# A change to a kernel

A Trainium2 kernel in raw Bass. Each change is traced through the code before it is run; then its result is given, and at the end why.

## The inputs

From the reference program:

~~~python
D_MODEL = 1024
BATCH = 1
SEQ = 512
DEPTH = 2
N_MEM = 256
EPS = 1e-6
MLA_HEADS = 8
MLA_Q_RANK = 384
MLA_KV_RANK = 256
MLA_NOPE = 64
MLA_ROPE = 32
MLA_V = 64
ROPE_BASE = 10000.0
Q_BLOCK = 128
HG_HEADS = 4
HG_KEY = 128
HG_VAL = 128
HG_CHUNK = 64
HG_KW = HG_HEADS * HG_KEY
HG_VW = HG_HEADS * HG_VAL
GM_GROUPS = 4
GM_GROUP_CH = 128
GM_CHUNK = 128
GM_WIDTH = GM_GROUPS * GM_GROUP_CH
X_HEADS = 4
X_HEAD_DIM = D_MODEL // X_HEADS
D_FF = -(-8 * D_MODEL // (3 * 256)) * 256
IN_SIZES = (MLA_Q_RANK, MLA_KV_RANK, MLA_ROPE,
            HG_KW, HG_KW, HG_VW, HG_VW,
            2 * GM_WIDTH,
            3 * D_MODEL)
IN_WIDTH = sum(IN_SIZES)
kernel_name = "hybrid_mla_hgrn2_gmlp_block"
_drawn_inputs = setup_inputs
def setup_inputs(seed: int = 0) -> dict:
    key = jax.random.key(seed)
    ks = iter(jax.random.split(key, 40))
    f32 = jnp.float32
    def w(shape, fan_in):
        return jax.random.normal(next(ks), shape, f32) * fan_in ** -0.5
    def gain(shape):
        return 1.0 + 0.05 * jax.random.normal(next(ks), shape, f32)
    L = DEPTH
    x = jax.random.normal(next(ks), (BATCH, SEQ, D_MODEL), f32)
    mem = jax.random.normal(next(ks), (BATCH, N_MEM, D_MODEL), f32)
    offset = jax.random.randint(next(ks), (BATCH, 1), 0, 1024, dtype=jnp.int32)
    positions = offset + jnp.arange(SEQ, dtype=jnp.int32)[None, :]
    return {
        "x": x, "mem": mem, "positions": positions,
        "mix_norm": gain((L, D_MODEL)),
        "w_in": w((L, D_MODEL, IN_WIDTH), D_MODEL),
        "mla_q_norm": gain((L, MLA_Q_RANK)),
        "mla_w_uq": w((L, MLA_Q_RANK, MLA_HEADS * (MLA_NOPE + MLA_ROPE)), MLA_Q_RANK),
        "mla_kv_norm": gain((L, MLA_KV_RANK)),
        "mla_w_ukv": w((L, MLA_KV_RANK, MLA_HEADS * (MLA_NOPE + MLA_V)), MLA_KV_RANK),
        "hg_lower_bounds": 0.5 * jax.random.normal(next(ks), (L, HG_KW), f32),
        "hg_head_norm": gain((L, HG_VAL)),
        "gm_ln_g": gain((L, GM_WIDTH)),
        "gm_ln_b": 0.02 * jax.random.normal(next(ks), (L, GM_WIDTH), f32),
        "gm_w_s": w((L, GM_GROUPS, GM_CHUNK, GM_CHUNK), GM_CHUNK),
        "gm_b_s": 1.0 + 0.02 * jax.random.normal(next(ks), (L, GM_GROUPS, GM_CHUNK), f32),
        "w_branch_a": w((L, MLA_HEADS * MLA_V, D_MODEL), MLA_HEADS * MLA_V),
        "w_branch_b": w((L, HG_VW, D_MODEL), HG_VW),
        "w_branch_c": w((L, GM_WIDTH, D_MODEL), GM_WIDTH),
        "w_mix_out": w((L, D_MODEL, D_MODEL), D_MODEL),
        "xa_norm": gain((L, D_MODEL)),
        "mem_norm": gain((L, D_MODEL)),
        "xa_w_q": w((L, D_MODEL, D_MODEL), D_MODEL),
        "xa_w_kv": w((L, D_MODEL, 2 * D_MODEL), D_MODEL),
        "xa_w_o": w((L, D_MODEL, D_MODEL), D_MODEL),
        "ffn_norm": gain((L, D_MODEL)),
        "ffn_w_in": w((L, D_MODEL, 2 * D_FF), D_MODEL),
        "ffn_w_out": w((L, D_FF, D_MODEL), D_FF),
        "final_norm": gain((D_MODEL,)),
    }
def setup_inputs(seed=0):
    import zlib
    import numpy as np
    out = dict(_drawn_inputs(seed))
    spreads = {}
    factors = {'mla_q_norm': 8.0,
     'mla_kv_norm': 6.441,
     'hg_lower_bounds': 12.187,
     'gm_ln_g': 3.35,
     'gm_ln_b': 8.0,
     'gm_b_s': 6.175,
     'xa_norm': 8.0,
     'mem_norm': 5.479}
    for name, (base, spread) in spreads.items():
        noise = np.random.default_rng([zlib.crc32(name.encode()), seed]).standard_normal(out[name].shape)
        drawn = base * np.exp(spread * noise) if base else spread * noise
        out[name] = __import__('jax').numpy.asarray(drawn.astype(out[name].dtype))
    for name, factor in factors.items():
        out[name] = (out[name] * factor).astype(out[name].dtype)
    return out
~~~

## The kernel

This version passes the check below. Parts that the changes do not touch are left out, as marked.

~~~python
from contextlib import ExitStack
import numpy as np
import concourse.bass as bass
from concourse import mybir
F32 = mybir.dt.float32
F32R = mybir.dt.float32r
BF16 = mybir.dt.bfloat16
I32 = mybir.dt.int32
ALU = mybir.AluOpType
ACT = mybir.ActivationFunctionType
AX = mybir.AxisListType
P = 128
DM, T, L, NM = 1024, 512, 2, 256
EPS = 1e-6
# ... lines 15 to 21 stand in the diff
FT = FF // P
O_CQ, O_CKV = 0, QR
# ... lines 24 to 35 left out
for _n, _k, _l in VECS:
    VROW[_n], VCUR[_n], VN[_n] = _r, _c, _k
# ... lines 38 to 48 stand in the diff
def constants():
    c = np.zeros((P, CCOLS), np.float32)
    i = np.arange(P)
    c[:, C_ID:C_ID + P] = np.eye(P)
    half = ROPE // 2
    c[:, C_TRI:C_TRI + P] = i[:, None] <= i[None, :]
# ... lines 55 to 69 stand in the diff
    return c
PART_OF = [(3,), (0, 1), (2,)]
# ... lines 72 to 74 left out
def key_blocks(blocks):
    return [(kb, [i for i in blocks if i >= kb]) for kb in range(max(blocks) + 1)]
# ... lines 77 to 94 stand in the diff
    for s in range(PARTS):
        now, f = (f[:3], f[3:]) if s < 4 else (f[:2], f[2:])
# ... lines 97 to 115 left out
UNITS = [s[1:] for s in PLAN if s[0] == "u"]
UNIT_AT = {s: n for n, s in enumerate(UNITS)}
NU = len(UNITS)
FO_KT = [8, 8, 6]
# ... lines 120 to 122 left out
NS, NR = 4, 3
LEFT_OUT = UNIT_AT[("y_b", 3)]
PLACE = [n + (n >= LEFT_OUT) for n in range(NU)]
# ... lines 126 to 152 left out
def build(nc, a, out, known):
    counted = {"mark": {}, "base": {}, "total": {}, "bank": {}, "last": {}}
    mark, base, total, bank_of, last_reader = (known.get(k, {}) for k in ("mark", "base", "total", "bank", "last"))
    phase = ["before"]
    count = {}
    with ExitStack() as ctx:
        sems = {}
        def sem(name):
            if name not in sems:
                sems[name] = ctx.enter_context(nc.semaphore(name))
            return sems[name]
        for e in ("tensor", "vector", "scalar", "gpsimd"):
            sem(e + "_done")
        def did(engine, *step):
            count[engine] = count.get(engine, 0) + 1
            counted["mark"][step] = (engine, phase[0], count[engine])
            return sem(engine + "_done"), 1
        def after(l, *step):
            engine, of, n = mark.get(step, ("tensor", "before", 1))
            s = sem(engine + "_done")
            if of == "before":
                return s, n
            b, t = base.get(engine, 1), total.get(engine, 1)
            if of == "after":
                return s, b + L * t + n
            if phase[0] == "after":
                return s, b + (L - 1) * t + n
            return s, l * t + (b + n)
        def own(l, engine):
            n = count.get(engine, 0)
            s = sem(engine + "_done")
            if phase[0] == "before":
                return s, n
            b, t = base.get(engine, 1), total.get(engine, 1)
            return (s, l * t + (b + n)) if phase[0] == "layer" else (s, b + L * t + n)
# ... lines 188 to 205 left out
        TILE = 2048
        start = (nc.sbuf_base + 31) // 32 * 32
        def at(name, tile, shape, dt=F32):
            return nc.alloc_sbuf_tensor_at(name, shape, dt, offset=start + int(tile * TILE))
        xT = at("xT", 0, [P, KT, T])
        hH = at("hH", 8, [P, KT, T], F32R)
        hL = at("hL", 16, [P, KT, T], F32R)
# ... lines 213 to 219 stand in the diff
        ident = at("ident", 51.75, [P, P])
        ones = at("ones", 52, [P, P])
# ... lines 222 to 224 left out
        vecs = at("vecs", 53, [P, P])
        cur = at("cur", 53.25, [P, 80])
# ... lines 227 to 233 stand in the diff
        rmt = at("rmt", 53.5625 + 96 / TILE, [P, TT])
        gms = at("gms", 53.5, [P, 4, TT])
        B0 = 53.625
        acc = at("acc", B0, [P, 8, T])
        RA, RB, RC = B0 + 8, B0 + 16, B0 + 24
        gate = at("gate", RC, [P, 2, T])
# ... lines 240 to 246 left out
        W = RC + 8
        rh = at("rh", W + 24.75, [P, T])
        gv = at("gv", B0, [P, TT, T])
        gu = at("gu", B0 + 4, [P, 4, T])
        gwT = at("gwT", RB + 4, [P, 4, P])
        gsum = at("gsum", RB + 5, [P, T])
        gws = at("gws", RB + 6, [P, 4, P])
        gbs = at("gbs", RB + 7, [P, 4, P])
        gcH = at("gcH", RA, [P, 4, T], F32R)
        gcL = at("gcL", RA + 4, [P, 4, T], F32R)
        hkq = at("hkq", W, [P, 2, 2, T])
# ... lines 258 to 276 stand in the diff
        cqH = at("cqH", W + 6, [P, 3, T], F32R)
        cqL = at("cqL", W + 9, [P, 3, T], F32R)
# ... lines 279 to 296 left out
        mt = at("mt", W + 16, [P, 2, DM])
# ... lines 298 to 305 left out
        xqH = at("xqH", RA, [P, KT, T], F32R)
        xqL = at("xqL", RC, [P, KT, T], F32R)
        xoH = at("xoH", W, [P, KT, T], F32R)
        xoL = at("xoL", RA, [P, KT, T], F32R)
        xp = at("xp", B0, [P, 2, 4, NM])
# ... lines 311 to 320 stand in the diff
        otok = at("otok", W, [P, TT, DM])
        PS = ctx.enter_context(nc.psum_tensor("PS", [P, 8, 512], F32))
        def bank(*step):
            return PS[:, bank_of.get(step, 0), :]
# ... lines 325 to 332 left out
        def source(l, name, j):
            def cols(w, lo, n, k0=0, kt=None):
                rows_ = w.shape[1] if kt is None else kt * P
# ... lines 336 to 434 left out
        def _(pe):
# ... lines 436 to 438 left out
            def take(l, step, reader, keep=False):
                b = 7 if keep else turn[0] % 7
                turn[0] += not keep
                if fresh[b]:
                    pe.wait_ge(*before(l, *last_reader.get(b, ("x0", 0))))
                elif readers[b]:
                    pe.wait_ge(*after(l, *readers[b]))
                fresh[b] = False
                readers[b] = reader
                counted["bank"][step] = b
                return PS[:, b, :]
# ... lines 450 to 465 left out
            def unit(l, name, j, begin=False):
# ... lines 467 to 548 left out
                elif name == "mix":
                    key = (lambda k: ("mg_lo", k)) if j == 0 else None
                    ins = product(take(l, me, ("ev", name, j)), tile(mgH), tile(mgL), key=key)
                elif name == "xk":
                    key = (lambda k: ("m_lo", k)) if j == 0 else None
                    ins = product(take(l, me, ("ev", name, j))[:, 0:NM], tile(mH), tile(mL), key=key)
# ... lines 555 to 565 left out
                elif name == "xo":
                    key = (lambda k: ("xo_lo", k)) if j == 0 else None
                    ins = in_two(tile(xoH), tile(xoL), key) if j < 2 else product(take(l, me, ("ev", name, j)), tile(xoH), tile(xoL), key=key)
                else:
# ... lines 570 to 573 left out
                    key = (lambda k: ("f_lo", k + sum(FO_KT[:third]))) if m_ == 0 else None
                    ins = product(fo_bank[0], tile(fH), tile(fL), first=(third == 0), last=(third == 2),
                                  key=key, k0=sum(FO_KT[:third]))
# ... lines 577 to 579 left out
            with pe.Fori(0, L) as l:
# ... lines 581 to 583 left out
                for step in PLAN:
# ... lines 585 to 612 left out
                    elif kind == "gm_sum":
                        o = take(l, ("gm_sum",), ("gb", 3))
                        pe.wait_ge(*after(l, "gwT", 3))
                        nc.tensor.matmul(o, ones[:], gwT[:].rearrange("p g t -> p (g t)"), start=True, stop=True).then_inc(*did("tensor", "gm_sum"))
                    elif kind == "gm_mix":
                        for g in range(4):
                            o = take(l, ("gm_mix", g), ("gm_b", g))
                            if g == 0:
                                pe.wait_ge(*after(l, "gm_n", TT - 1))
# ... lines 622 to 689 stand in the diff
                        o = take(l, ("hg_norm", h), ("o_t", h))
                        pe.wait_ge(*after(l, "o_n", h))
                        for i in range(TT):
                            ins = nc.tensor.transpose(o[:, i * P:(i + 1) * P], onrm[:, i * P:(i + 1) * P], ident[:])
                        ins.then_inc(*did("tensor", "hg_norm", h))
# ... lines 695 to 710 left out
                    elif kind == "mla_s":
                        s = step[1]
                        quad, blocks = part(s)
                        if s % 3 == 0:
                            ready = [("q_roped", quad), ("ev", "qn", 2 * quad + 1), ("ev", "kn", 2 * quad + 1)]
# ... lines 716 to 836 left out
        def _(act):
            starts("scalar")
            act.dma_start(ident[:], a["consts"][:, C_ID:C_ID + P]).then_inc(sem("ident_in"), 16)
# ... lines 840 to 842 left out
                act.dma_start(t, a["consts"][:, c0:c0 + t.shape[-1]]).then_inc(sem("tables_in"), 16)
# ... lines 844 to 864 left out
            def split(l, n):
                act.wait_ge(*raw_in(l, n))
                if PLACE[n] >= NS:
                    nm, j = UNITS[user(PLACE[n] - NS)]
# ... lines 869 to 884 left out
            with act.Fori(0, L) as l:
# ... lines 886 to 897 left out
                act.dma_start(gws[:], a["gm_w_s"][bass.ds(l, 1)].rearrange("o g t s -> t (o g) s")).then_inc(sem("gws_in"), 16)
                act.dma_start(gbs[:].rearrange("p g t -> p (g t)"),
                              a["gm_b_s"].rearrange("l g t -> l (g t)")[bass.ds(l, 1), :].broadcast_to([P, T]))\
# ... lines 901 to 907 stand in the diff
                        name, j = step[1:]
# ... lines 909 to 912 left out
                        if name == "gu":
                            act.wait_ge(*after(l, "sc", name, j))
                            nc.scalar.activation(gu[:, j, :], gu[:, j, :], ACT.Gelu).then_inc(*did("scalar", "ev", name, j))
# ... lines 916 to 941 left out
                        elif name in ("cq", "ckv"):
                            act.wait_ge(*after(l, "sc", name, j))
                            src = cq[j][:] if name == "cq" else ckv[:, j, :]
# ... lines 945 to 991 left out
                    elif kind == "lb":
                        act.wait_ge(*after(l, "lb_shift"))
                        nc.scalar.activation(lbw[:, 1, :], lbw[:, 0, :], ACT.Exp).then_inc(*did("scalar", "lb_exp"))
# ... lines 995 to 998 left out
                        act.wait_ge(*own(l, "scalar"))
# ... lines 1000 to 1008 stand in the diff
                        nc.scalar.activation(hk[:, h % 2, :], t3[:], ACT.Exp, scale=-1.0).then_inc(*did("scalar", "k_exp", h))
                        act.wait_ge(*after(l, "f_t", h))
                        nc.scalar.activation(t0[:], t2[:], ACT.Abs, bias=lbc[:, 3, h:h + 1]).then_inc(*did("scalar", "d_abs", h))
                        act.wait_ge(*own(l, "scalar"))
                        nc.scalar.activation(t0[:], t0[:], ACT.Exp, scale=-1.0).then_inc(*did("scalar", "d_exp", h))
                        act.wait_ge(*own(l, "scalar"))
                        nc.scalar.activation(t1[:], t0[:], ACT.Ln, bias=1.0).then_inc(*did("scalar", "d_ln", h))
                    elif kind == "gm_mean":
                        act.wait_ge(*after(l, "gm_mean"))
                        for i in range(TT):
                            nc.scalar.activation(gsum[:], gv[:, i, :], ACT.Square, bias=gms[:, 1, i:i + 1], accum_out=gms[:, 2, i:i + 1])\
                                .then_inc(*did("scalar", "gm_sq", i))
                            act.wait_ge(*own(l, "scalar"))
                        nc.scalar.activation(gms[:, 3, :], gms[:, 2, :], ACT.Sqrt, scale=1.0 / 512, bias=EPS).then_inc(*did("scalar", "gm_std"))
                    elif kind == "gm_mix":
# ... lines 1024 to 1047 stand in the diff
                        if h or half:
                            act.wait_ge(*after(l, "hg_state", *((h, 0) if half else (h - 1, 1))))
                        nc.scalar.activation(suft[:].rearrange("p i c -> p (i c)"), bank("hg_suft", h, half)[:, 0:2 * P], ACT.Copy)\
                            .then_inc(*did("scalar", "suft", h, half))
                    elif kind == "hg_out" and step[2] == 1:
                        h = step[1]
                        act.wait_ge(*after(l, "hg_out", h, 1))
# ... lines 1055 to 1082 left out
                    elif kind == "mla_s":
# ... lines 1084 to 1088 left out
                        for hh in range(4):
                            for c, i in enumerate(blocks):
                                r, x = slice(c * P, (c + i + 1) * P), hh * len(blocks) + c
                                nc.scalar.activation(mp[:, s % 2, hh, r], bank("mla_s", s, hh)[:, r], ACT.Exp,
                                                     scale=float(NOPE + ROPE) ** -0.5, bias=ssm[:, s % 2, 1, x:x + 1],
# ... lines 1094 to 1103 left out
                    elif kind == "mla_v":
                        s = step[1]
                        act.wait_ge(*after(l, "mla_v", s))
                        dst, src = heads_of(oaH, s), bank("mla_v", s)
# ... lines 1108 to 1117 left out
                    elif kind == "mem":
                        for k in range(KT):
                            act.wait_ge(*after(l, "m_t", k // 2))
                            nc.scalar.activation(mH[:, k, :], bank("m_t", k // 2)[:, (k % 2) * NM:(k % 2 + 1) * NM], ACT.Copy,
                                                 scale=col("mem_norm", k)).then_inc(*did("scalar", "m_hi", k))
# ... lines 1123 to 1153 left out
                act.wait_ge(*after(None, "ev", "fo", kt) if kt >= KT // 2 else (sem("mix_h_ready"), L * KT + kt + 1))
# ... lines 1155 to 1171 left out
        def _(dve):
# ... lines 1173 to 1212 left out
            def normed(l, me, dst, src, scale):
                V.tensor_tensor(dst, src, scale, ALU.mult).then_inc(*did("vector", *me))
            def low(l, dst, src, hi, waits, *step):
                dve.wait_ge(*after(l, *waits))
                V.tensor_tensor(dst, src, hi.bitcast(F32), ALU.subtract).then_inc(*did("vector", *step))
            def angle_op(k):
# ... lines 1219 to 1240 stand in the diff
                    V.tensor_tensor(weights_of(n, wL, NS, 1), weights_of(n, raw, NR, 1), weights_of(n, wH, NS, 1).bitcast(F32), ALU.subtract)
                V.tensor_tensor(weights_of(n, wL, NS), weights_of(n, raw, NR), weights_of(n, wH, NS).bitcast(F32), ALU.subtract)\
                    .then_inc(sem("weights_low"), 1)
            with dve.Fori(0, L) as l:
# ... lines 1245 to 1257 left out
                for step in READERS_PLAN:
# ... lines 1259 to 1266 left out
                    elif kind == "lb":
# ... lines 1268 to 1298 left out
                        for rnd, (src, dst) in enumerate(((lbw[:, 6], lbv[:, 2, :]), (lbv[:, 0, :], lbv[:, 1, :]))):
# ... lines 1300 to 1314 left out
                            V.tensor_tensor(dst, lbw[:, 2], lbw[:, 5], ALU.add).then_inc(*did("vector", "lb_log", rnd))
                        dve.wait_ge(*own(l, "vector"))
                        V.tensor_scalar(lbv[:, 3, :], lbv[:, 2, :], -1.0, None, ALU.mult).then_inc(*did("vector", "lb_neg"))
                        dve.wait_ge(*own(l, "vector"))
                        for q in range(4):
                            V.tensor_copy(lbc[:, q, :], lbv[:, q, bass.ds(l * 4, 4)]).then_inc(*did("vector", "lbc", q))
                    elif kind == "angle":
# ... lines 1322 to 1333 stand in the diff
                        for g in range(4):
                            V.tensor_tensor(gwT[:, g, :], bank("gm_ws")[:, g * P:(g + 1) * P], tri[:], ALU.mult)\
# ... lines 1336 to 1352 left out
                            V.scalar_tensor_tensor(out=gbs[:, g, :], in0=bank("gm_sum")[:, g * P:(g + 1) * P], scalar=col("gm_ln_b", g),
                                                   in1=gbs[:, g, :], op0=ALU.mult, op1=ALU.add).then_inc(*did("vector", "gb", g))
# ... lines 1355 to 1365 left out
                    elif kind == "f_1":
# ... lines 1367 to 1374 left out
                        V.tensor_scalar(t2[:], t2[:], lbc[:, 1, h:h + 1], None, ALU.add).then_inc(*did("vector", "f_t", h))
                    elif kind == "f_3":
                        h = step[1]
                        dve.wait_ge(*after(l, "k_exp", h))
                        V.tensor_scalar(hk[:, h % 2, :], hk[:, h % 2, :], lbc[:, 0, h:h + 1], None, ALU.mult).then_inc(*did("vector", "hk", h))
# ... lines 1380 to 1431 stand in the diff
                        dve.wait_ge(*after(l, "o_std", h))
                        V.reciprocal(osum, osum).then_inc(*did("vector", "o_r", h))
                        dve.wait_ge(*own(l, "vector"))
                        V.tensor_tensor(onrm[:].rearrange("p (i v) -> p i v", i=TT), bank("hg_out", h).rearrange("p (i v) -> p i v", i=TT),
                                        osum.rearrange("p (i o) -> p i o", o=1).broadcast_to([P, TT, P]), ALU.mult).then_inc(*did("vector", "o_n", h))
# ... lines 1437 to 1440 left out
                        V.scalar_tensor_tensor(out=onrm[:], in0=bank("hg_norm", h), scalar=col("hg_head_norm"), in1=hsg[:, h % 2, :],
                                               op0=ALU.mult, op1=ALU.mult).then_inc(*did("vector", "o_t", h))
# ... lines 1443 to 1457 left out
                    elif kind in ("kr_rot", "q_rot"):
                        if kind == "kr_rot":
                            src, dst, done = krt[:], kro[:], ("kr_roped",)
                        else:
                            src, dst, done = qt[:, step[1], :], qr[:, step[1], :], ("q_roped", step[1])
# ... lines 1463 to 1671 left out
~~~

## The check

Each version is built for the chip and then run in the instruction-level simulator with its race detector on. The run must end, and the outputs must be finite and agree with the reference within bounds. A version can fail by a data race, a semaphore race, a deadlock, NaN or inf, wrong values, a read of memory that it has not written, or a refusal by the build. The simulator fills memory that was never written with NaN and refuses most reads of bytes that still belong to an earlier tile.

## Change 1, to the kernel above

~~~diff
--- before.py
+++ after.py
@@ -15,7 +15,7 @@
 KT = DM // P
 TT = T // P
 QR, KVR, NOPE, ROPE, VD, HA = 384, 256, 64, 32, 64, 8
-HG, CH = 4, 64
+HG, CH = 4, 32
 NCH = T // CH
 XH, XD = 4, 256
 FF = 2816
@@ -38,11 +38,11 @@
     _r += _k * _l
     _c += _k
 VROWS, VCOLS = _r, _c
-LEVELS = [32, 16, 8, 4, 2, 1]
+LEVELS = [16, 8, 4, 2, 1]
 NL = len(LEVELS)
 CUM, SUF = NL, NL + 1
 C_ID, C_TRI, C_IDB, C_NEGB, C_SEG = 0, P, 2 * P, 5 * P // 2, 3 * P
-C_MASK = C_SEG + (NL + 2) * CH
+C_MASK = C_SEG
 C_FREQ = C_MASK + (NL + 1) * CH
 CCOLS = C_FREQ + 2
 TABLES = 4
@@ -55,15 +55,10 @@
     for c0, v in ((C_IDB, np.eye(P)), (C_NEGB, np.where(i[None, :] > i[:, None], NEG, 0.0))):
         halves = (v.astype(np.float32).view(np.uint32) >> 16).astype(np.uint16)
         c[:, c0:c0 + P // 2] = halves.view(np.float32)
-    s, t = i[:, None] % CH, np.arange(CH)[None, :]
+    ms, mt = i[:, None] % CH, np.arange(CH)[None, :]
     for n, h in enumerate(LEVELS):
-        same = s // (2 * h) == t // (2 * h)
-        up_s, up_t = (s // h) % 2 == 1, (t // h) % 2 == 1
-        c[:, C_SEG + n * CH:C_SEG + (n + 1) * CH] = same & ((up_t & up_s & (s <= t)) | (~up_t & ~up_s & (s > t)))
-        c[:, C_MASK + n * CH:C_MASK + (n + 1) * CH] = same & ~up_s & up_t
-    c[:, C_SEG + CUM * CH:C_SEG + (CUM + 1) * CH] = s <= t
-    c[:, C_SEG + SUF * CH:C_SEG + (SUF + 1) * CH] = s > t
-    c[:, C_MASK + NL * CH:C_MASK + (NL + 1) * CH] = s == t
+        c[:, C_MASK + n * CH:C_MASK + (n + 1) * CH] = (ms // (2 * h) == mt // (2 * h)) & ((ms // h) % 2 == 0) & ((mt // h) % 2 == 1)
+    c[:, C_MASK + NL * CH:C_MASK + (NL + 1) * CH] = ms == mt
     freq = (10000.0 ** (-np.arange(0, ROPE, 2) / ROPE)).astype(np.float32)
     c[:, C_FREQ] = freq[i % half]
     c[:, C_FREQ + 1] = np.where(i % ROPE < half, -1.0, 1.0)
@@ -77,18 +72,17 @@
 def plan():
     u = lambda name, j=0: ("u", name, j)
     p = [("lb",), u("gv", 0), u("gv", 1), ("sqs_last",), u("gv", 2), u("gv", 3), ("norm", "mix"), u("hf", 0), ("spread",), ("angle", 0), ("gm_mean",), ("gm_ws",)]
-    p += [u("gu", 0), ("f_1", 0), ("gm_var",), u("gu", 1), ("gm_sum",), ("f_2", 0), u("gu", 2), ("f_3", 0), ("angle", 1), u("gu", 3), ("f_4", 0), ("angle", 2)]
-    p += [("gm_mix",), u("hq", 0), ("angle", 3), u("hg", 0), u("hi", 0), ("angle", 4), u("hi", 1), u("hi", 2), ("sin",), ("hg_lf", 0), u("hi", 3), u("gate_c", 0), ("hg_exp", 0, 0)]
+    p += [u("gu", 0), ("f_1", 0), ("gm_var",), u("gu", 1), ("gm_sum",), ("f_2", 0), u("gu", 2), ("f_3", 0), u("gu", 3), ("hg_b", 0), ("gm_mix",), u("hq", 0)]
+    p += [("angle", 1), u("hg", 0), ("hg_m", 0), u("hi", 0), u("hi", 1), u("hi", 2), ("sin",), u("hi", 3)]
     for h in range(HG):
         n = h + 1
         more = n < HG
         nxt = [u("hf", n), u("hq", n), u("hg", n)] if more else [u("cq", 0), u("cq", 1), u("cq", 2)]
-        p += ([("hg_lf", h), u("gate_c", 2 * h), ("hg_out", h - 1, 1), ("hg_exp", h, 0), u("y_c", 2 * h), ("hg_rs", h - 1), nxt[0]] if h else
-              [nxt[0], u("y_c", 2 * h)])
-        p += [("hg_attn", h, 0), u("gate_c", 2 * h + 1), ("hg_state", h, 0)] + ([("f_1", n)] if more else [])
-        p += ([("hg_norm", h - 1)] if h else []) + [u("y_c", 2 * h + 1)] + ([("hg_ob", h - 1)] if h else []) + [("hg_exp", h, 1)]
-        p += [nxt[1], ("hg_out", h, 0)] + ([("f_2", n)] if more else []) + [("hg_attn", h, 1)] + ([("f_3", n), ("f_4", n)] if more else [])
-        p += [nxt[2], ("hg_state", h, 1)] + ([] if more else [u("gate_b", 0), ("hg_out", h, 1)])
+        p += [u("gate_c", 2 * h)] + ([("hg_out", h - 1, 1), ("hg_m", h), u("y_c", 2 * h), ("hg_rs", h - 1), nxt[0]] if h else [u("y_c", 2 * h), nxt[0]])
+        p += [("hg_attn", h, 0), u("gate_c", 2 * h + 1), ("hg_state", h, 0)] + ([("hg_norm", h - 1)] if h else []) + [("hg_attn", h, 1)]
+        p += ([("f_1", n)] if more else []) + [nxt[1], u("y_c", 2 * h + 1), ("hg_out", h, 0)]
+        p += ([("f_2", n)] if more else []) + ([("hg_ob", h - 1)] if h else []) + [nxt[2], ("hg_state", h, 1)]
+        p += [("f_3", n), ("hg_b", n)] if more else [u("gate_b", 0), ("hg_out", h, 1)]
     p += [("cq_split",), u("ckv", 0), ("norm_q",), ("hg_rs", HG - 1), u("ckv", 1), u("kr"), u("qr"), ("norm_kv",), ("hg_norm", HG - 1)]
     p += [("kr_rot",), u("qn", 0), ("rkv",), ("q_rot", 0), ("hg_ob", HG - 1), ("q_rot", 1), u("kn"), u("v"), u("qn", 1), u("gate_b", 1)]
     f = [x for h in range(8) for x in (u("y_b", h), u("gate_b", h + 2) if h < 6 else u("gate_a", h - 6))]
@@ -213,7 +207,6 @@
         raw = at("raw", 24, [P, NR, 1024])
         wH = at("wH", 30, [P, NS, 1024], F32R)
         wL = at("wL", 38, [P, NS, 1024], F32R)
-        segM = at("segM", 46, [P, (NL + 2) * CH], F32R)
         mask = at("mask", 48, [P, NL + 1, CH])
         cosT = at("cosT", 49.75, [P, T])
         sinT = at("sinT", 50.75, [P, T])
@@ -227,7 +220,7 @@
         lbv = at("lbv", 53.25 + 320 / TILE, [P, 4, L * 4])
         lbc = at("lbc", 53.25 + 448 / TILE, [P, 4, 4])
         smx = at("smx", 53.5, [P, 2, 4, 4])
-        eb = at("eb", 53.5625, [P, 2, 4])
+        eb = at("eb", 53.5 + 64 / TILE, [P, 2, 8])
         columns = at("columns", 53.5625 + 32 / TILE, [P, 16])
         rkt, mst, rft, freq = columns[:, 0:4], columns[:, 4:8], columns[:, 8:12], columns[:, 12:14]
         osum = rft
@@ -258,19 +251,19 @@
         hk, hq = hkq[:, :, 0, :], hkq[:, :, 1, :]
         hsg = at("hsg", W + 4, [P, 2, T])
         hvt = [at("hvt" + str(i), place, [P, HG * P]) for i, place in enumerate((W + 6, W + 7, RC + 6, RC + 7))]
-        hlf = at("hlf", W + 8, [P, NCH, 2, CH], F32R)
-        lfS = [at("lfS0", W + 10, [P, NCH // 2, P], F32R), at("lfS1", 47, [P, NCH // 2, P], F32R)]
+        gsums = at("gsums", 47, [P, T])
+        restart = at("restart", W + 18, [P, T])
         t0 = at("t0", W + 11, [P, T])
         t1 = at("t1", W + 12, [P, T])
         t2 = at("t2", W + 13, [P, T])
         t3 = at("t3", W + 14, [P, T])
-        dec = at("dec", W + 15, [P, NL + 2, 4, CH])
-        st = at("st", W + 19, [P, NCH, P])
+        dec = [at("dec" + str(i), place, [P, T]) for i, place in enumerate((W + 15, W + 16, W + 17, 46, W + 8, W + 9, W + 10))]
+        st = at("st", W + 19, [P, 8, P])
         suft = at("suft", W + 21, [P, 2, P])
-        attn = at("attn", W + 21.5, [P, 2, CH])
-        mprod = at("mprod", W + 23, [P, NL + 1, CH])
+        attn = at("attn", W + 21.5, [P, 2, 2, CH])
+        mprod = at("mprod", W + 23, [P, 2, NL + 1, CH])
         onrm = at("onrm", W + 22, [P, T])
-        qcum = at("qcum", RC + 2, [P, 2, 2, P])
+        qcum = at("qcum", W + 23.75, [P, 2, 2, P])
         obH = at("obH", RB, [P, 4, T], F32R)
         obL = at("obL", RB + 4, [P, 4, T], F32R)
         cq = [at("cq" + str(k), W + place, [P, T]) for k, place in enumerate((0, 1, 4))]
@@ -311,10 +304,9 @@
         xptH = at("xptH", B0 + 4, [P, 2, 2, T], F32R)
         fH = at("fH", B0, [P, FT, T], F32R)
         fL = at("fL", W, [P, FT, T], F32R)
-        seg = at("seg", W + 19, [P, (NL + 2) * CH])
         pos = at("pos", W + 22, [P, T], I32)
-        ang = at("ang", W + 23, [P, T])
-        red, kk = (at("red0", W + 15, [P, T]), at("red1", W + 16, [P, T])), at("turns", W + 21, [P, T])
+        ang = at("ang", RB, [P, T])
+        red, kk = at("red", RB + 1, [P, T]), at("turns", W + 21, [P, T])
         rows = at("rows", W, [P, P])
         lbw = at("lbw", W + 0.25, [P, 8, L * 4])
         xin = at("xin", RA, [P, TT, DM])
@@ -622,68 +614,56 @@
                             for i in range(TT):
                                 ins = nc.tensor.matmul(o[:, i * P:(i + 1) * P], gv[:, i, g * P:(g + 1) * P], gwT[:, g, :], start=True, stop=True)
                             ins.then_inc(*did("tensor", "gm_mix", g))
-                    elif kind == "hg_lf":
-                        h = step[1]
-                        pe.wait_ge(*after(l, "lfL", h))
-                        for half in range(2):
-                            o = take(l, ("hg_lf", h, half), ("lfS", h, half))
-                            for c in range(4):
-                                ins = nc.tensor.transpose(o[:, c * P:(c + 1) * P], hlf[:, 4 * half + c].rearrange("p two t -> p (two t)").bitcast(F32), ident[:])
-                            ins.then_inc(*did("tensor", "hg_lf", h, half))
-                    elif kind == "hg_exp":
-                        h, half = step[1:]
-                        pe.wait_ge(sem("tables_in"), 16 * TABLES)
-                        if half == 0:
-                            pe.wait_ge(*after(l, "lfS", h, 1))
-                        if h == 0 and half == 0:
-                            pe.wait_ge(*after(l, "segM"))
-                        for c in range(4):
-                            o = take(l, ("hg_exp", h, half, c), ("dec", h, half, c))
-                            nc.tensor.matmul(o, lfS[half][:, c, :], segM[:], start=True, stop=True).then_inc(*did("tensor", "hg_exp", h, half, c))
                     elif kind == "hg_attn":
                         h, half = step[1:]
                         o = take(l, ("hg_suft", h, half), ("suft", h, half))
-                        pe.wait_ge(*after(l, "dec_k", h, half))
+                        if half == 0:
+                            pe.wait_ge(*after(l, "dec_k", h))
                         for i in range(2):
-                            ins = nc.tensor.transpose(o[:, i * P:(i + 1) * P], dec[:, SUF, 2 * i:2 * i + 2, :].rearrange("p c t -> p (c t)"), ident[:])
+                            ins = nc.tensor.transpose(o[:, i * P:(i + 1) * P], dec[SUF][:, (2 * half + i) * P:(2 * half + i + 1) * P], ident[:])
                         ins.then_inc(*did("tensor", "hg_suft", h, half))
-                        pe.wait_ge(*after(l, "dec_all", h, half))
+                        if half == 0:
+                            pe.wait_ge(*after(l, "dec_all", h))
+                        o = take(l, ("hg_attn", h, half), ("attn_m", h, half))
                         for i in range(2):
-                            o = take(l, ("hg_attn", h, half, i), ("attn_m", h, half, i))
                             for n in range(NL + 1):
-                                for e in range(2):
-                                    c = 2 * i + e
-                                    tok = slice((4 * half + c) * CH, (4 * half + c + 1) * CH)
-                                    k_, q_ = (dec[:, n, c, :], dec[:, n, c, :]) if n < NL else (hk[:, h % 2, tok], hq[:, h % 2, tok])
-                                    ins = nc.tensor.matmul(o[e * CH:(e + 1) * CH, n * CH:(n + 1) * CH], k_, q_, start=True, stop=True)
-                            ins.then_inc(*did("tensor", "hg_attn", h, half, i))
+                                for c in range(4):
+                                    tok = slice(half * T // 2 + (4 * i + c) * CH, half * T // 2 + (4 * i + c + 1) * CH)
+                                    k_ = dec[n][:, tok] if n < NL - 1 else hk[:, h % 2, tok]
+                                    q_ = dec[n][:, tok] if n < NL else hq[:, h % 2, tok]
+                                    col0 = (i * (NL + 1) + n) * CH
+                                    ins = nc.tensor.matmul(o[c * CH:(c + 1) * CH, col0:col0 + CH], k_, q_, start=True, stop=True)
+                        ins.then_inc(*did("tensor", "hg_attn", h, half))
                     elif kind == "hg_state":
                         h, half = step[1:]
-                        o = [take(l, ("hg_state", h, half, q), ("st", h, half)) for q in range(2)]
+                        o = [take(l, ("hg_state", h, half, q), ("st", h, half)) for q in range(4)]
                         if h == half == 0:
                             pe.wait_ge(*after(l, "hi_ev", TT - 1))
                         pe.wait_ge(*after(l, "suft", h, half))
-                        for c in range(4):
-                            i, q = c // 2, slice((c % 2) * CH, (c % 2 + 1) * CH)
-                            ins = nc.tensor.matmul(o[c % 2][:, i * P:(i + 1) * P], suft[q, i, :], hvt[2 * half + i][q, h * P:(h + 1) * P],
+                        for c in range(8):
+                            i, q = c // 4, slice((c % 4) * CH, (c % 4 + 1) * CH)
+                            ins = nc.tensor.matmul(o[c % 4][:, i * P:(i + 1) * P], suft[q, i, :], hvt[2 * half + i][q, h * P:(h + 1) * P],
                                                    start=True, stop=True)
                         ins.then_inc(*did("tensor", "hg_state", h, half))
                     elif kind == "hg_out":
                         h, half = step[1:]
                         if half == 0:
                             ob_bank = take(l, ("hg_out", h), ("o_n", h), keep=True)
+                        ready = [("st", h, half), ("attn", h, half)]
+                        pe.wait_ge(*after(l, *max(ready, key=lambda x: mark.get(x, (0, 0, 0))[2])))
                         for i in range(2):
                             ii = 2 * half + i
-                            pe.wait_ge(*after(l, "attn", h, half, i))
-                            if i == 0:
-                                pe.wait_ge(*after(l, "st", h, half))
-                            rows_ = [slice(c * CH, (c + 1) * CH) for c in range(2)]
-                            for c, r in enumerate(rows_):
-                                if 2 * ii + c:
-                                    nc.tensor.matmul(ob_bank[r, ii * P:(ii + 1) * P], qcum[:, half, i, r], st[:, 2 * ii + c, :], start=True, stop=False)
-                            for c, r in enumerate(rows_):
-                                ins = nc.tensor.matmul(ob_bank[r, ii * P:(ii + 1) * P], attn[r, i, :], hvt[ii][r, h * P:(h + 1) * P],
-                                                       start=(2 * ii + c == 0), stop=True)
+                            for c in range(4):
+                                if 4 * ii + c:
+                                    r = slice(c * CH, (c + 1) * CH)
+                                    nc.tensor.matmul(ob_bank[r, ii * P:(ii + 1) * P], qcum[:, half, i, r], st[:, (4 * ii + c) % 8, :],
+                                                     start=(i == 0 or 4 * ii + c == 4), stop=False, skip_group_check=True)
+                        for i in range(2):
+                            ii = 2 * half + i
+                            for c in range(4):
+                                r = slice(c * CH, (c + 1) * CH)
+                                ins = nc.tensor.matmul(ob_bank[r, ii * P:(ii + 1) * P], attn[r, half, i, :], hvt[ii][r, h * P:(h + 1) * P],
+                                                       start=False, stop=True, skip_group_check=True)
                         ins.then_inc(*did("tensor", "hg_out", h, half))
                     elif kind == "hg_norm":
                         h = step[1]
@@ -901,7 +881,6 @@
                     .then_inc(sem("gbs_in"), 16)
                 act.dma_start(mask[:].rearrange("p n t -> p (n t)"), a["consts"][:, C_MASK:C_MASK + (NL + 1) * CH]).then_inc(sem("mask_in"), 16)
                 act.dma_start(pos[:], a["positions"].broadcast_to([P, T])).then_inc(sem("pos_in"), 16)
-                act.dma_start(seg[:], a["consts"][:, C_SEG:C_SEG + (NL + 2) * CH]).then_inc(sem("seg_in"), 16)
                 for step in READERS_PLAN:
                     kind = step[0]
                     if kind == "u":
@@ -1000,9 +979,11 @@
                         for k in (2, 3):
                             nc.scalar.activation(lbw[:, k, :], lbw[:, k, :], ACT.Ln).then_inc(*did("scalar", "lb_ln1", k))
                     elif kind == "sin":
-                        act.wait_ge(*after(l, "angle", 17))
-                        nc.scalar.activation(sinT[:], red[0][:], ACT.Sin, scale=freq[:, 1:2]).then_inc(*did("scalar", "sin"))
-                        nc.scalar.activation(cosT[:], red[1][:], ACT.Sin).then_inc(*did("scalar", "cos"))
+                        act.wait_ge(*after(l, "angle", 8))
+                        nc.scalar.activation(sinT[:], red[:], ACT.Sin, scale=freq[:, 1:2]).then_inc(*did("scalar", "sin"))
+                        nc.scalar.activation(cosT[:], red[:], ACT.Sin, scale=0.5).then_inc(*did("scalar", "sin_half"))
+                        act.wait_ge(*own(l, "scalar"))
+                        nc.scalar.activation(cosT[:], cosT[:], ACT.Square).then_inc(*did("scalar", "cos"))
                     elif kind == "f_2":
                         h = step[1]
                         act.wait_ge(*after(l, "f_sp", h))
@@ -1024,24 +1005,13 @@
                         for g in range(4):
                             act.wait_ge(*after(l, "gc", g))
                             nc.scalar.activation(gcH[:, g, :], gu[:, g, :], ACT.Copy).then_inc(*did("scalar", "gc_hi", g))
-                    elif kind == "hg_lf":
-                        h = step[1]
-                        for half in range(2):
-                            act.wait_ge(*after(l, "hg_lf", h, half))
-                            nc.scalar.activation(lfS[half][:].rearrange("p c k -> p (c k)"), bank("hg_lf", h, half), ACT.Copy)\
-                                .then_inc(*did("scalar", "lfS", h, half))
-                    elif kind == "f_4":
-                        h = step[1]
-                        act.wait_ge(*after(l, "lf", h))
-                        if h:
-                            act.wait_ge(*after(l, "hg_lf", h - 1, 1))
-                        nc.scalar.activation(hlf[:, :, 0, :], t0[:].rearrange("p (c t) -> p c t", t=CH), ACT.Copy).then_inc(*did("scalar", "lfH", h))
-                    elif kind == "hg_exp":
-                        h, half = step[1:]
-                        for c in range(4):
-                            act.wait_ge(*after(l, "hg_exp", h, half, c))
-                            nc.scalar.activation(dec[:, :, c, :], bank("hg_exp", h, half, c).rearrange("p (n t) -> p n t", t=CH), ACT.Exp)\
-                                .then_inc(*did("scalar", "dec", h, half, c))
+                    elif kind == "hg_b":
+                        h = step[1]
+                        for n in (SUF, 0, 1, 2, 3):
+                            act.wait_ge(*after(l, "sums", h, n))
+                            nc.scalar.activation(dec[n][:], dec[n][:], ACT.Exp).then_inc(*did("scalar", "dec", h, n))
+                        for n, src in ((NL - 1, t0), (CUM, gsums)):
+                            nc.scalar.activation(dec[n][:], src[:], ACT.Exp).then_inc(*did("scalar", "dec", h, n))
                     elif kind == "hg_attn":
                         h, half = step[1:]
                         act.wait_ge(*after(l, "hg_suft", h, half))
@@ -1219,22 +1189,22 @@
                 x_ = ang[:]
                 if k < 2:
                     return V.tensor_copy(x_, pos[:]) if k == 0 else V.tensor_scalar(x_, x_, freq[:, 0:1], None, ALU.mult)
-                q, k = divmod(k - 2, 8)
-                red_, turns = red[q][:], kk[:]
+                k -= 2
+                red_, turns = red[:], kk[:]
                 two_pi = 2 * np.pi
                 c1 = 6.28125
                 c2 = float(np.float32(round((two_pi - c1) * 2 ** 20) / 2 ** 20))
                 c3 = two_pi - c1 - c2
                 if k == 0:
-                    return V.tensor_scalar(turns, x_, 1.0 / two_pi, 0.25 * q, ALU.mult, ALU.add)
+                    return V.tensor_scalar(turns, x_, 1.0 / two_pi, None, ALU.mult)
                 if k in (1, 2):
                     return V.tensor_scalar(turns, turns, 1.5 * 2 ** 23, None, ALU.add if k == 1 else ALU.subtract)
                 if k in (3, 4, 5):
                     return V.scalar_tensor_tensor(out=red_, in0=turns, scalar=-(c1, c2, c3)[k - 3], in1=x_ if k == 3 else red_,
                                                   op0=ALU.mult, op1=ALU.add)
                 if k == 6:
-                    return V.tensor_scalar(red_, red_, q * float(np.pi / 2), 3.1415925, ALU.add, ALU.min)
-                return V.tensor_scalar(red_, red_, -3.1415925, None, ALU.max)
+                    return V.tensor_scalar(red_, red_, 3.1415925, -3.1415925, ALU.min, ALU.max)
+                raise ValueError(k)
             def weight_low(l, n):
                 dve.wait_ge(*after(l, "hi", n))
                 if UNITS[n][0] in ("qn", "kn"):
@@ -1322,12 +1292,12 @@
                         if step[1] == 0:
                             dve.wait_ge(sem("tables_in"), 16 * TABLES)
                             dve.wait_ge(sem("pos_in"), l * 16 + 16)
-                        for k in range(4 * step[1], min(4 * step[1] + 4, 18)):
+                        for k in range(5 * step[1], min(5 * step[1] + 5, 9)):
                             dve.wait_ge(*own(l, "vector"))
                             angle_op(k).then_inc(*did("vector", "angle", k))
                     elif kind == "sin":
-                        dve.wait_ge(sem("seg_in"), l * 16 + 16)
-                        V.tensor_copy(segM[:], seg[:]).then_inc(*did("vector", "segM"))
+                        dve.wait_ge(*after(l, "cos"))
+                        V.tensor_scalar(cosT[:], cosT[:], -2.0, 1.0, ALU.mult, ALU.add).then_inc(*did("vector", "cosines"))
                     elif kind == "gm_ws":
                         dve.wait_ge(sem("tables_in"), 16 * TABLES)
                         dve.wait_ge(*after(l, "gm_ws"))
@@ -1380,52 +1350,71 @@
                         dve.wait_ge(*after(l, "d_ln", h))
                         V.scalar_tensor_tensor(out=t0[:], in0=t2[:], scalar=lbc[:, 2, h:h + 1], in1=t1[:], op0=ALU.max, op1=ALU.add)\
                             .then_inc(*did("vector", "lf", h))
-                    elif kind == "f_4":
-                        h = step[1]
-                        low(l, hlf[:, :, 1, :], t0[:].rearrange("p (c t) -> p c t", t=CH), hlf[:, :, 0, :], ("lfH", h), "lfL", h)
-                    elif kind == "hg_exp":
-                        h, half = step[1:]
-                        dve.wait_ge(*after(l, "dec", h, half, 3))
-                        dve.wait_ge(*after(l, "hk", h))
-                        V.tensor_copy(eb[:, half, :], dec[:, CUM, :, CH - 1]).then_inc(*did("vector", "eb", h, half))
-                        tok = slice(4 * half * CH, 4 * (half + 1) * CH)
-                        q_, k_ = (t[:, h % 2, tok] for t in (hq, hk))
-                        flat = lambda n: dec[:, n].rearrange("p c t -> p (c t)")
-                        V.tensor_tensor(flat(SUF), flat(SUF), k_, ALU.mult).then_inc(*did("vector", "dec_k", h, half))
-                        for n, w in enumerate(LEVELS):
-                            d = flat(n).rearrange("p (b two w) -> p b two w", two=2, w=w)
-                            kq = bass.AP(hkq, (h % 2) * 2 * T + 4 * half * CH, [[4 * T, P], [2 * w, 4 * CH // (2 * w)], [T + w, 2], [1, w]])
-                            V.tensor_tensor(d, d, kq, ALU.mult).then_inc(*did("vector", "dec_l", h, half, n))
-                        dve.wait_ge(*after(l, "eb", h, half))
-                        V.tensor_tensor(qcum[:, half].rearrange("p i t -> p (i t)"), flat(CUM), q_, ALU.mult).then_inc(*did("vector", "dec_all", h, half))
+                    elif kind == "hg_b":
+                        h = step[1]
+                        chunks = lambda t: t[:].rearrange("p (c t) -> p c t", t=CH)
+                        if h == 0:
+                            V.memset(restart[:], 1.0).then_inc(*did("vector", "ones"))
+                            dve.wait_ge(*own(l, "vector"))
+                            V.memset(chunks(restart)[:, :, 0:1], 0.0).then_inc(*did("vector", "restart"))
+                        else:
+                            dve.wait_ge(*after(l, "dec", h - 1, CUM))
+                        dve.wait_ge(*own(l, "vector"))
+                        V.tensor_tensor_scan(gsums[:], restart[:], t0[:], 0.0, ALU.mult, ALU.add).then_inc(*did("vector", "gsums", h))
+                        dve.wait_ge(*own(l, "vector"))
+                        V.tensor_tensor(chunks(dec[SUF]), chunks(gsums)[:, :, CH - 1:CH].broadcast_to([P, NCH, CH]), chunks(gsums), ALU.subtract)\
+                            .then_inc(*did("vector", "sums", h, SUF))
+                        for n, w in enumerate(LEVELS[:-1]):
+                            d, g = (x[:].rearrange("p (b two w) -> p b two w", two=2, w=w) for x in (dec[n], gsums))
+                            middle = g[:, :, 0, w - 1:w].broadcast_to([P, T // (2 * w), w])
+                            V.tensor_tensor(d[:, :, 0, :], middle, g[:, :, 0, :], ALU.subtract).then_inc(*did("vector", "sums_0", h, n))
+                            V.tensor_tensor(d[:, :, 1, :], g[:, :, 1, :], middle, ALU.subtract).then_inc(*did("vector", "sums", h, n))
+                    elif kind == "hg_m":
+                        h = step[1]
+                        q_, k_ = (t[:, h % 2, :] for t in (hq, hk))
+                        dve.wait_ge(*after(l, "dec", h, SUF))
+                        dve.wait_ge(*own(l, "vector"))
+                        V.tensor_tensor(dec[SUF][:], dec[SUF][:], k_, ALU.mult).then_inc(*did("vector", "dec_k", h))
+                        if h == 0:
+                            dve.wait_ge(*after(l, "ev", "hq", h))
+                        for n, w in enumerate(LEVELS[:-1]):
+                            dve.wait_ge(*after(l, "dec", h, n))
+                            d = dec[n][:].rearrange("p (b two w) -> p b two w", two=2, w=w)
+                            kq = bass.AP(hkq, (h % 2) * 2 * T, [[4 * T, P], [2 * w, T // (2 * w)], [T + w, 2], [1, w]])
+                            V.tensor_tensor(d, d, kq, ALU.mult).then_inc(*did("vector", "dec_l", h, n))
+                        dve.wait_ge(*after(l, "dec", h, CUM))
+                        V.tensor_tensor(dec[NL - 1][:], dec[NL - 1][:], q_, ALU.mult).then_inc(*did("vector", "dec_l", h, NL - 1))
+                        V.tensor_copy(eb[:].rearrange("p a c -> p (a c)"), dec[CUM][:].rearrange("p (c t) -> p c t", t=CH)[:, :, CH - 1]).then_inc(*did("vector", "eb", h))
+                        if h:
+                            dve.wait_ge(*after(l, "hg_out", h - 1, 1))
+                        V.tensor_tensor(qcum[:].rearrange("p a i t -> p (a i t)"), dec[CUM][:], q_, ALU.mult).then_inc(*did("vector", "dec_all", h))
                     elif kind == "hg_attn":
                         h, half = step[1:]
-                        if h or half:
-                            dve.wait_ge(*after(l, "hg_out", *((h, 0) if half else (h - 1, 1))))
-                        else:
+                        if h:
+                            dve.wait_ge(*after(l, "hg_out", h - 1, half))
+                        elif half == 0:
                             dve.wait_ge(sem("mask_in"), l * 16 + 16)
-                        for i in range(2):
-                            dve.wait_ge(*after(l, "hg_attn", h, half, i))
-                            dve.wait_ge(*own(l, "vector"))
-                            V.tensor_tensor(mprod[:], mask[:], bank("hg_attn", h, half, i)[:, 0:(NL + 1) * CH].rearrange("p (n t) -> p n t", t=CH),
-                                            ALU.mult).then_inc(*did("vector", "attn_m", h, half, i))
-                            dve.wait_ge(*own(l, "vector"))
-                            V.tensor_reduce(attn[:, i, :], mprod[:].rearrange("p n t -> p t n"), AX.X, ALU.add)\
-                                .then_inc(*did("vector", "attn", h, half, i))
+                        dve.wait_ge(*after(l, "hg_attn", h, half))
+                        dve.wait_ge(*own(l, "vector"))
+                        V.tensor_tensor(mprod[:].rearrange("p i n t -> p i (n t)"), mask[:].rearrange("p (o n) t -> p o (n t)", o=1).broadcast_to([P, 2, (NL + 1) * CH]),
+                                        bank("hg_attn", h, half)[:, 0:2 * (NL + 1) * CH].rearrange("p (i x) -> p i x", i=2), ALU.mult)\
+                            .then_inc(*did("vector", "attn_m", h, half))
+                        dve.wait_ge(*own(l, "vector"))
+                        V.tensor_reduce(attn[:, half], mprod[:].rearrange("p i n t -> p i t n"), AX.X, ALU.add).then_inc(*did("vector", "attn", h, half))
                     elif kind == "hg_state":
                         h, half = step[1:]
                         dve.wait_ge(*after(l, "hg_state", h, half))
-                        for c in range(4):
-                            cc = 4 * half + c
+                        for c in range(8):
+                            cc = 8 * half + c
                             if cc == NCH - 1:
                                 continue
-                            u = bank("hg_state", h, half, c % 2)[:, c // 2 * P:(c // 2 + 1) * P]
-                            nm = ("st", h, half) if (c == 3 or cc == NCH - 2) else ("s", h, cc)
+                            u = bank("hg_state", h, half, c % 4)[:, c // 4 * P:(c // 4 + 1) * P]
+                            nm = ("st", h, half) if (c == 7 or cc == NCH - 2) else ("s", h, cc)
                             if cc == 0:
                                 V.tensor_copy(st[:, 1, :], u).then_inc(*did("vector", *nm))
                             else:
                                 dve.wait_ge(*own(l, "vector"))
-                                V.scalar_tensor_tensor(out=st[:, cc + 1, :], in0=st[:, cc, :], scalar=eb[:, half, c:c + 1], in1=u,
+                                V.scalar_tensor_tensor(out=st[:, (cc + 1) % 8, :], in0=st[:, cc % 8, :], scalar=eb[:, half, c:c + 1], in1=u,
                                                        op0=ALU.mult, op1=ALU.add).then_inc(*did("vector", *nm))
                     elif kind == "hg_rs":
                         h = step[1]
~~~

### Trace

1. The diff, in order.
 - Constants: `CH` 64 to 32, so `NCH`=16, `NL`=5, `CUM`=5, `SUF`=6. `C_MASK`=384, `C_FREQ`=576. Segment tables go.
 - Plan: `hg_lf`, `f_4` and `hg_exp` go. `hg_b` and `hg_m` come. Angle shrinks to two steps.
 - SBUF: `segM`, `hlf`, `lfS`, `seg` go. `gsums`, `restart` and seven `dec` tiles come. `eb`, `st`, `attn`, `mprod`, `qcum`, `ang`, `red` change.
 - Tensor: attention shares one bank per half, state takes four, output has new start flags.
 - Scalar: cosine by squaring a half-angle sine; exponentials in `hg_b`.
 - Vector: nine angle ops, a cosine fixup, the scan and differences, products, masks, and an 8-slot state ring.

2. Do the moved tiles collide? A tile is 2048 bytes. `dec` sits at W+15, 16, 17, 46, W+8, 9, 10; `t0` to `t3` at W+11 to 14; `restart` W+18; `st` (1024 floats) W+19 to 21; `suft` to 21.5; `attn` (128 floats) to 21.75; `onrm` W+22 to 23; `mprod` (384 floats) to 23.75; `qcum` to 24.75, where `rh` begins. `gsums` is 47 to 48, `mask` follows. `gms` takes 64 bytes at 53.5, `eb` the next 64, ending at 53.5625 before `columns`. `smx` overlaps `eb`, but belongs to the later attention phase. No simultaneous overlap appears among the printed names.

3. Is the scan right? `tensor_tensor_scan(gsums, restart, t0, 0.0, mult, add)` gives state = restart * state + t0, with zeros at tokens 0, 32, ..., 480. The own wait lies between the memset of ones, the zeros and the scan. Level 16 writes middle minus g in the lower half and g minus middle in the upper half, middle being g at index 15 of each 32. All exponents are sums of log gates. Level 1 uses raw `hk` and `exp(t0)` times q: for s even and t=s+1 the decay is exactly the gate of t. `kq` starts at `(h % 2) * 2 * T`, and its `T + w` step moves from k to the q of the upper half. The algebra holds.

4. Are `t0`, `gsums` and `dec` safe across heads? Scalar reads `t0` and `gsums` last, ending in `("dec", h, CUM)`. Vector `hg_m` waits for that before `f_1` of the next head, and `hg_b` waits for `dec, h - 1, CUM`. PE reads `dec` in both `hg_attn` halves; vector waited for `hg_attn, h, 1` before it writes the next sums. Scalar's unpaired write of `dec[4]` follows its wait on `sums, h, 3`, which carries the same order. For q in `hg_m`, h=0 has `after(l, "ev", "hq", h)`, needed since `hg_b 0` precedes that unit; later heads have `hq` ahead of `hg_b`.

5. After the loop, `cqH` covers W+6 to 9 and `cqL` W+9 to 12, over `dec[4]`, `dec[5]`, `dec[6]`. Scalar waits for `hg_out, 3, 1` before `cq_split`, and vector has waited for `hg_attn, 3, 1`. Closed.

6. PSUM in attention: column `(i * 6 + n) * 32` ends at 384, inside one bank; outputs start at partitions 0, 32, 64, 96, legal column tiles by the Trainium skill's TensorE page. Vector reads columns 0:384 as [P,2,192], then reduces [P,2,32,6] to [P,2,32]. `attn[:, half]` waits for `hg_out, h - 1, half`. The first head waits for the mask.

7. State: chunk c uses row tile c%4 and bank `o[c % 4]`, so different row tiles never share a bank here. Reads use the same c%4 and c//4. The ring: half 0 writes slots 1 to 7, then cc=7 writes 0. Half 1 starts at cc=8 reading slot 0, writing slot 1, and ends at cc=14, writing 7. Could slot 1 be overwritten while `hg_out(h,0)` reads it? PE issues `hg_out(h,0)` before `hg_state(h,1)`, and the skill's TensorE page states matmuls complete in program order, so vector's wait on the latter covers it. `hg_out(h-1,1)` likewise precedes `hg_state(h,0)`.

8. Written bits in bank 7, which the Trainium skill's PSUM page ties to bank × quadrant. Half 0, i=0: c=1,2,3 start True. i=1: c=0 (chunk 4) starts True, clearing quadrant 0; c=1..3 do not start and overwrite clear bits. Then the attention product of chunk 0 finds its bit clear and overwrites; all others add. Half 1: i=0 starts all four quadrants, clearing bits but not finished data; i=1 overwrites, attention adds. Each attention row tile c writes only quadrant c. The sums are right.

9. `hg_out` waits only for the larger mark of `st` and `attn`; both are vector counts, and `st(h,half)` comes later, covering `attn` and `dec_all`. `qcum` is rewritten only after `hg_out, h - 1, 1`.

10. Can the seven rotating banks lock? Before `hg_state(h,0)` the takes are gate_c, y_c, hf, suft, attn, gate_c. State takes reuse banks whose readers (up to the hf evacuation) stand earlier in the printed plan. `hg_norm` then reuses suft's bank, attention half 1 reuses attn's and gate_c's. The following `hq` waits for `st(h,0)`, which needs only an already issued product. No cycle.

11. Angle: steps run k=0..4 and 5..8; `sin` waits for 8. cos = 1 - 2 sin²(x/2), the own wait stands before Square, and vector waits for `cos` before rewriting `cosT`; the printed rotation step runs on vector. `ang` and `red` at RB precede `obH`; whether a left-out scratch lives there is not printed.

12. New marks: `("ones",)` is recorded by the memset of `restart`. If the left-out setup used the same mark for the `ones` buffer and early waits looked it up, they would no longer get the setup's count. Those lines are left out, so this stays a doubt. The scratch of the left-out squares in scalar `hg_out` is likewise unseen.

13. Weighing: no printed line yields a fault. The riskiest new access is the 8-slot `st` ring overwritten in half 1, closed by `dve.wait_ge(*after(l, "hg_state", h, half))` behind `hg_out(h,0)` in PE order. The version is expected to pass, with residual risk in left-out names and buffers.

Verdict before the run: it passes the check (chance of passing: 75 in 100).

### Result

The version passed the check.

## Why change 1 passed

A near version read memory that it had not written, or went out of bounds:

~~~text
RuntimeError: Attempt to read data for sbuf tensor ang_158 (id: 115) accessed memory that's potentially conflicting with
  - gcL_89 (line 203, 
~~~

From that version to this one:

~~~diff
--- before.py
+++ after.py
@@ -306,6 +306,6 @@
         fL = at("fL", W, [P, FT, T], F32R)
         pos = at("pos", W + 22, [P, T], I32)
-        ang = at("ang", RA + 5, [P, T])
-        red, kk = at("red", RA + 6, [P, T]), at("turns", W + 21, [P, T])
+        ang = at("ang", RB, [P, T])
+        red, kk = at("red", RB + 1, [P, T]), at("turns", W + 21, [P, T])
         rows = at("rows", W, [P, P])
         lbw = at("lbw", W + 0.25, [P, 8, L * 4])
@@ -1298,5 +1298,5 @@
                     elif kind == "sin":
                         dve.wait_ge(*after(l, "cos"))
-                        V.tensor_scalar(cosT[:], cosT[:], -2.0, 1.0, ALU.mult, ALU.add).then_inc(*did("vector", "cos"))
+                        V.tensor_scalar(cosT[:], cosT[:], -2.0, 1.0, ALU.mult, ALU.add).then_inc(*did("vector", "cosines"))
                     elif kind == "gm_ws":
                         dve.wait_ge(sem("tables_in"), 16 * TABLES)
~~~

`ang` must survive `("gm_mix",)`. The new plan puts `("angle", 0)` before it and `("angle", 1)` after it. With `range(5 * step[1], min(5 * step[1] + 5, 9))` the second step starts at k=5, which becomes 3 after `k -= 2`. That operation takes `in1=x_`, that is `ang`.

The near version placed `ang` at `RA + 5`, inside `gcL`, which is four tiles from `RA + 4` to `RA + 8`. The gating branch fills `gcL` around `gm_mix`, so the later read of `ang` met bytes held by `gcL`. The message names exactly this pair, `ang_158` and `gcL_89`.

Here `at("ang", RB, [P, T])` and `at("red", RB + 1, [P, T])` end at `RB + 2`. They clear `gcL`, which ends at `RB`, and `gwT`, which starts at `RB + 4`. `obH` takes `RB` only from `("hg_ob", 0)`, after `sin`. The deciding rule is the check's refusal of a read of another tile's bytes, seen in the message.

The rename to `"cosines"` removes a second fault. Both engines recorded `"cos"`, and `counted["mark"][step]` keeps the last. The vector block stands later, so `dve.wait_ge(*after(l, "cos"))` would likely have waited for vector's own next increment (not run).

On a chip. No chip run of this version is shown, and a pass in the simulator leaves that open.

The trace in hindsight. The forecast was right. Steps 3, 7 and 8 carry the arithmetic: scan, state ring and written bits recount correctly. Step 11 reached `ang` and `red` but never asked whether `ang` stays live across `gm_mix`, nor compared it with `gcL`; step 2's claim of no overlap gave no such lifetime either.

Step 10 is false for head 0: "The following `hq` waits for `st(h,0)`". There is no `hg_norm` take there, so, at one take per unit, the next `hq` gets the bank of `gate_c` 1. The absence of a cycle stands.

The pass settles, in the simulator, the doubts in steps 11 and 12 about left-out scratch at `RB` and the mark `("ones",)`. Step 10 also rested on left-out unit code.

To carry over. When a reordered plan splits a computation around another step, check each scratch tile read in the second part against every tile filled in between. When a step name is added, check that no other engine records the same name.
